# A change to a kernel

A Trainium2 kernel in Tile. Each change is traced through the code before it is run; then its result is given, and at the end why.

## The inputs

From the reference program:

~~~python
D_MODEL = 1024
BATCH = 1
SEQ = 1024
DEPTH = 1
CHUNK = 64
Q_BLOCK = 128
EPS = 1e-6
MLA_HEADS = 8
QK_NOPE = 64
QK_ROPE = 32
QK_HEAD = QK_NOPE + QK_ROPE
V_HEAD = 64
Q_LORA = 256
KV_LORA = 128
ROPE_THETA = 10000.0
LRU_WIDTH = 1024
LRU_BLOCKS = 8
LRU_BW = LRU_WIDTH // LRU_BLOCKS
CONV_WIDTH = 4
LRU_C = 8.0
PEER_HEADS = 8
N_KEYS = 128
N_EXPERTS = N_KEYS * N_KEYS
PEER_DKEY = 256
PEER_HALF = PEER_DKEY // 2
PEER_TOPK = 16
TOKEN_BLOCK = 128
IN_COLS = Q_LORA + KV_LORA + QK_ROPE + 2 * LRU_WIDTH + 2 * D_MODEL
IN_SPLITS = [Q_LORA, Q_LORA + KV_LORA, Q_LORA + KV_LORA + QK_ROPE,
             Q_LORA + KV_LORA + QK_ROPE + LRU_WIDTH,
             Q_LORA + KV_LORA + QK_ROPE + 2 * LRU_WIDTH]
kernel_name = "hybrid_mla_rglru_peer_chunk_causal"
~~~

The reference program's inputs, by name, type and shape:

~~~text
x: float32 [1, 1024, 1024]
c: float32 [1, 1024]
positions: int32 [1, 1024]
w_ada: float32 [1, 1024, 6144]
b_ada: float32 [1, 6144]
norm1_g: float32 [1, 1024]
w_in: float32 [1, 1024, 4512]
q_a_norm_g: float32 [1, 256]
w_uq: float32 [1, 256, 768]
kv_a_norm_g: float32 [1, 128]
w_ukv: float32 [1, 128, 1024]
q_norm_g: float32 [1, 96]
k_norm_g: float32 [1, 96]
w_o_attn: float32 [1, 512, 1024]
conv_w: float32 [1, 4, 1024]
conv_b: float32 [1, 1024]
w_rg: float32 [1, 8, 128, 128]
b_rg: float32 [1, 1024]
w_ig: float32 [1, 8, 128, 128]
b_ig: float32 [1, 1024]
lru_lambda: float32 [1, 1024]
w_o_lru: float32 [1, 1024, 1024]
w_out: float32 [1, 1024, 1024]
norm2_g: float32 [1, 1024]
w_query: float32 [1, 1024, 2048]
sub_keys: float32 [1, 8, 2, 128, 128]
expert_u: float32 [1, 16384, 1024]
expert_v: float32 [1, 16384, 1024]
~~~

## The kernel

This version passes the check below. Parts that the changes do not touch are left out, as marked.

~~~python
import math
from contextlib import ExitStack
import numpy as np
import concourse.bass as bass
import concourse.tile as tile
from concourse import mybir
F32 = mybir.dt.float32
F32R = mybir.dt.float32r
I32 = mybir.dt.int32
BF16 = mybir.dt.bfloat16
U32 = mybir.dt.uint32
AF = mybir.ActivationFunctionType
ALU = mybir.AluOpType
AX = mybir.AxisListType
S, D, T, H = 1024, 1024, 512, 8
# ... lines 16 to 27 stand in the diff
RATE = 0.91
PREP = 12
# ... lines 30 to 44 left out
class Slices:
    def __init__(self, pool):
        self.pool, self.at, self.big = pool, 1024, None
# ... lines 48 to 54 stand in the diff
        return t.rearrange("p (a b) -> p a b", a=shape[1]) if len(shape) == 3 else t
class Pair:
    def __init__(self, a, b, tags):
        self.a, self.b, self.tags = a, b, tags
    def tile(self, shape, dt, tag, name, bufs=None):
        kw = {} if bufs is None else dict(bufs=bufs)
        return (self.b if tag in self.tags else self.a).tile(shape, dt, tag=tag, name=name, **kw)
class Builder:
    def __init__(self, ctx, tc, I, out, dbg=None, stop=None):
        self.ctx, self.tc, self.nc, self.I, self.out = ctx, tc, tc.nc, I, out
# ... lines 65 to 67 left out
        self.cp = enter(tc.tile_pool(name="consts", bufs=1))
# ... lines 69 to 75 stand in the diff
    def split(self, hi, lo, src, eng=None):
        self.nc.scalar.copy(hi, src)
        (eng or self.nc.vector).tensor_tensor(lo, src, b32(hi), op=ALU.subtract)
    def mm3(self, out, lh, ll, rh, rl, start, stop):
        nc = self.nc
        nc.tensor.matmul(out, lh, rh, start=start, stop=False)
        nc.tensor.matmul(out, lh, rl, start=False, stop=False)
# ... lines 83 to 89 stand in the diff
        wt = self.fp.tile([128, 2, cols], F32R, tag="whl", bufs=2, name="whl")
        self.split(wt[:, 0, :], wt[:, 1, :], raw, eng)
        return wt
    def rsqrt(self, pool, v, n, name):
# ... lines 94 to 96 left out
        nc.vector.tensor_single_scalar(t.bitcast(I32), v.bitcast(I32), 1, op=ALU.logical_shift_right)
        nc.vector.tensor_scalar(y.bitcast(I32), t.bitcast(I32), -1, 0x5F3759DF, op0=ALU.mult, op1=ALU.add)
        for _ in range(4):
            nc.vector.tensor_tensor(t, y, y, op=ALU.mult)
            nc.vector.scalar_tensor_tensor(t, t, -0.5, v, op0=ALU.mult, op1=ALU.mult)
# ... lines 102 to 107 stand in the diff
        if name in self.dbg:
            self.nc.sync.dma_start(self.dbg[name], ap)
    def consts(self):
        nc, cp, I = self.nc, self.cp, self.I
        self.cst = cp.tile([128, 528], F32, name="cst")
        nc.sync.dma_start(self.cst, I["cst"])
        self.ident = self.cst[:, 0:128]
        self.iota = self.cst[:, 128:256]
        self.iob = cp.tile([128, 16], BF16, name="iob")
        nc.vector.tensor_copy(self.iob, self.iota[:, 0:16])
        self.invf = self.cst[:, 256:272]
        self.mask = self.cst[0:1, 272:528].rearrange("p (a b) -> p a b", a=2)
        self.cols = cp.tile([128, 104], F32, name="cols")
        nc.sync.dma_start(self.cols, I["cols"])
# ... lines 122 to 128 left out
    def ada_start(self):
        nc, cp = self.nc, self.cp
        c = self.cols[:, 0:8]
        self.cs = cs = cp.tile([128, 8], F32, name="cs")
# ... lines 133 to 136 left out
        self.A = cp.tile([128, 2, 8], F32, name="Acol")
        self.B = [self.modT[:, 0:8], self.modT[:, 24:32]]
    def ada(self, g):
        nc, fp, I = self.nc, self.fp, self.I
        t = {}
        def step(dk, h):
            if dk == 0 and h == 0:
# ... lines 144 to 150 stand in the diff
                nc.tensor.matmul(t["ps"][32 * n:32 * n + 1, :], self.cs[:, dk:dk + 1], w[:, m * 512:(m + 1) * 512],
                                 start=(dk == 0), stop=(dk == 7), tile_position=(0, 32 * n))
        def whole(dk):
            if dk == 0:
                t["ps"] = self.psum([128, 512], "ps_ada")
            w = self.b8([128, 2048], F32, "wada")
# ... lines 157 to 163 left out
        def end():
# ... lines 165 to 186 left out
    def prep(self, ap):
        nc, I = self.nc, self.I
# ... lines 189 to 197 left out
        big = 12582912.0
        nc.vector.tensor_scalar(kk, ang2, 1.0 / TWO_PI, big, op0=ALU.mult, op1=ALU.add)
        nc.vector.tensor_scalar(kk, kk, big, None, op0=ALU.subtract)
# ... lines 201 to 216 left out
        gr = ap.tile([128, 2, 32], F32, name="gr")
# ... lines 218 to 236 left out
        nc.vector.tensor_scalar(k8, k8, big, None, op0=ALU.subtract)
# ... lines 238 to 268 left out
    def normalise(self, xs, junk):
        nc, fp = self.nc, self.fp
        ss = fp.tile([128, 4], F32, tag="ss", bufs=2, name="ss")
        for i, x in enumerate(xs):
            nc.scalar.activation(junk(i), x, AF.Square, accum_out=ss[:, i:i + 1])
        nc.vector.tensor_scalar(ss, ss, 1.0 / D, EPS, op0=ALU.mult, op1=ALU.add)
        rs = self.rsqrt(fp, ss, 4, "rsn")
        for i, x in enumerate(xs):
            nc.vector.tensor_scalar(x, x, rs[:, i:i + 1], None, op0=ALU.mult)
    def transposed(self, xs, k, hs, eng=None, p=None):
        nc, fp = self.nc, self.fp
# ... lines 280 to 297 left out
    def b8(self, shape, dt, name):
        return self.fp.tile(shape, dt, tag="b8", bufs=10, name=name)
    def four(self, name):
        return [self.b8([128, 4, 512], F32R, name) for _ in range(4)]
# ... lines 302 to 304 left out
    def head(self, p):
        nc, I, fp = self.nc, self.I, self.fp
        t0 = p * T
        s = self.heads_of[p] = {}
        eng = nc.gpsimd if p else None
# ... lines 310 to 320 stand in the diff
            for j, t in enumerate(s["hT"]):
# ... lines 322 to 324 left out
        def project(u):
            if u == 0:
                s["ps"] = [self.psum([128, 416], "ps_c") for _ in range(4)]
# ... lines 328 to 352 left out
        def turn(i):
            if p == 0:
                self.pump(EARLY[1])
            cl = s.pop(("cl", i))
# ... lines 357 to 361 left out
            self.rope(s["kr"][:, i, :].rearrange("p (a b) -> p a b", a=2)[:, None, :, :],
# ... lines 363 to 369 stand in the diff
            self.split(w[:, 0, :], w[:, 1, :], raw)
# ... lines 371 to 376 left out
        st = [load, start] + [put(dk) for dk in range(early)]
        if p == 0:
            st += self.ada(0)
        st += [lambda: s.update(hT=self.four("hT"))]
        for dk in range(8):
            st += [put(dk + early)] if dk + early < 8 else []
# ... lines 383 to 389 left out
    def part(self, p):
        nc, I, fp = self.nc, self.I, self.fp
# ... lines 392 to 407 left out
        rec = self.lru(p, hs, gb)
        if self.stop == "lru":
# ... lines 410 to 412 left out
        if self.stop == "merge":
            return
        self.ffn_in(p, yT)
    def attention(self, p):
        nc, I, fp = self.nc, self.I, self.fp
        s = self.heads_of.pop(p)
        clT, kr, krs = s["clT"], s["kr"], s["krs"]
        wq, wkv = s["wq"], s["wkv"]
        qs = [self.b8([128, 2, 8, 96], F32, "qn") for _ in range(2)]
        ks = [self.b8([128, 2, 8, 96], F32, "kn") for _ in range(2)]
        vn = self.b8([128, 4, 512], F32, "vn")
        rq = fp.tile([128, 4, 8], F32, tag="rq", bufs=2, name="rq")
        def block(i):
            q, k = qs[i // 2][:, i % 2, :, :], ks[i // 2][:, i % 2, :, :]
            cs = slice(i * 128, (i + 1) * 128)
            pq = [self.psum([128, 4, 96], "ps_q") for _ in range(2)]
# ... lines 429 to 432 left out
            pk = [self.psum([128, 4, 128], "ps_kv") for _ in range(2)]
# ... lines 434 to 448 left out
            for hf in range(2):
# ... lines 450 to 453 left out
                nc.scalar.copy(vn[:, i, hf * 256:(hf + 1) * 256].rearrange("p (a b) -> p a b", a=4), pk[hf][:, :, 64:128])
# ... lines 455 to 458 left out
        attn = self.b8([128, 4, 512], F32R, "attnh"), self.b8([128, 4, 512], F32R, "attnl")
        nk = 4 * (p + 1)
        heads = {}
        def keys(h, blocks):
            t = heads.setdefault(h, {})
# ... lines 464 to 470 stand in the diff
                        t["vold"] = fp.tile([128, 4, 128], F32, tag="vold", bufs=2, name="vold")
                        nc.sync.dma_start(t["vold"], self.d_v[:, :, h * 64:h * 64 + 128])
                    else:
                        t["vold"] = heads[h - 1]["vold"]
            for i in blocks:
                cs = slice(i * 128, (i + 1) * 128)
                nc.tensor.transpose(t["pq"][:, cs], qs[i // 2][:, i % 2, h, :], self.ident)
                nc.tensor.transpose(t["pk"][:, cs], ks[i // 2][:, i % 2, h, :], self.ident)
            if 3 in blocks:
                nc.scalar.copy(t["q"], t.pop("pq"))
                nc.scalar.activation(t["k"][:, p * 512:(p + 1) * 512], t.pop("pk"), AF.Copy, scale=self.gqk)
                if p == 0:
                    nc.sync.dma_start(self.d_k[h], t["k"][:, 0:512])
        def values(h, i, P):
            t = heads[h]
            hp = h // 2
# ... lines 487 to 491 left out
            for b in range(0, n, 4):
                w = min(4, n - b) * 128
                pt = self.psum([128, 512], "ps_pT")
                for kb in range(b, min(b + 4, n)):
                    nc.tensor.transpose(pt[:, (kb - b) * 128:(kb - b + 1) * 128], P[:, kb * 128:(kb + 1) * 128], self.ident)
                pT = fp.tile([128, 512], F32, tag="t2", name="PT")
                nc.scalar.copy(pT[:, :w], pt[:, :w])
                pTs.append(pT)
            def mix():
                for kb in range(n):
                    v = t["vold"][:, kb, :] if kb < p * 4 else vn[:, kb - p * 4, hp * 128:(hp + 1) * 128]
                    nc.tensor.matmul(t["o"][:, qc], v, pTs[kb // 4][:, (kb % 4) * 128:(kb % 4 + 1) * 128],
                                     start=(kb == 0), stop=(kb == n - 1))
                if i == 3:
                    r = slice((h % 2) * 64, (h % 2) * 64 + 64)
                    self.split(attn[0][r, hp, :], attn[1][r, hp, :], t["o"][r, :])
# ... lines 508 to 510 left out
        for i in range(1, 4):
            if p == 0:
                self.pump(EARLY[2])
            block(i)
            keys(0, [i - 1])
        if p == 0:
            self.pump(EARLY[3])
# ... lines 518 to 522 left out
        for u in range(len(units) + lag + 1):
            if u < len(units):
# ... lines 525 to 527 left out
                probs[u] = self.softmax(p, i, heads[h]["q"], heads[h]["k"], rq[:, i, h:h + 1])
            if 0 <= u - lag < len(units):
                mixes[u - lag] = values(*units[u - lag], probs.pop(u - lag))
            if 0 <= u - lag - 1 < len(units):
                mixes.pop(u - lag - 1)()
            self.pump(self.rate["unit"][p])
# ... lines 534 to 536 left out
        return attn
# ... lines 538 to 544 stand in the diff
        sp = []
        for n, (a, b) in enumerate(pcs):
            ps = self.psum([128, 512], "ps_s")
            last = b == C
            nc.tensor.matmul(ps[:, :b - a], qT[:, i * 128:(i + 1) * 128], kT[:, a:b], start=True, stop=not last)
# ... lines 550 to 556 left out
        nm = fp.tile([128, 1], F32, tag="nm", bufs=4, name="nm")
# ... lines 558 to 580 left out
    def sum3(self, ps, terms):
        nc = self.nc
        for n, (lh, ll, rh, rl) in enumerate(terms):
            nc.tensor.matmul(ps, lh, rh, start=(n == 0), stop=False)
            nc.tensor.matmul(ps, lh, rl, start=False, stop=False)
        for n, (lh, ll, rh, rl) in enumerate(terms):
            st = nc.tensor.matmul(ps, ll, rh, start=False, stop=(n == len(terms) - 1))
        return st
    def lru(self, p, hs, gb):
        nc, I, fp = self.nc, self.I, self.fp
        cols = self.cols
        rec = self.four("rec")
        rs = self.acc8(rec)
# ... lines 594 to 604 stand in the diff
        def conv(n):
# ... lines 606 to 613 left out
            nc.scalar.activation(xc, ps, AF.Identity, scale=cols[:, 24 + 24 + n:25 + 24 + n], bias=cols[:, 56 + n:57 + n])
            for k in range(3):
                nc.vector.scalar_tensor_tensor(xc, xb[:, k:k + 512], cols[:, 24 + k * 8 + n:25 + k * 8 + n], xc,
                                               op0=ALU.mult, op1=ALU.add)
        def gates(n):
            m = n % G
            _, rr, uu, bx = grp[n // G]
            xc = xcs.pop(n)
            wr = fp.tile([128, 2, 128], F32, tag="wr", bufs=2, name="wr")
# ... lines 623 to 632 left out
        def scan(g):
            ge, rr, uu, bx = grp.pop(g)
# ... lines 635 to 638 left out
            nc.vector.scalar_tensor_tensor(uu, rr, 1.0, uu, op0=ALU.add, op1=ALU.mult)
            nc.vector.tensor_tensor(bx, bx, uu, op=ALU.mult)
            for m in range(G):
                n = g * G + m
                hh = uu[:, m, :]
                nc.vector.tensor_tensor_scan(hh, rr[:, m, :], bx[:, m, :], self.carry[:, n:n + 1],
                                             op0=ALU.mult, op1=ALU.add)
                nc.vector.tensor_copy(self.carry[:, n:n + 1], hh[:, 511:512])
            nc.vector.tensor_tensor(uu, uu, ge, op=ALU.mult)
            for m in range(G):
                hi, lo = rs(g * G + m)
                self.split(hi, lo, uu[:, m, :])
        for g in range(8 // G):
# ... lines 652 to 665 stand in the diff
    def merge_a(self, p, hs, attn):
        nc, I, fp = self.nc, self.I, self.fp
        at = lambda k: (attn[0][:, k, :], attn[1][:, k, :])
        yf = [self.b8([128, 4, 512], F32, "yf") for _ in range(2)]
        for m in range(8):
# ... lines 671 to 675 left out
            self.lin(ppa, wt, at, 4)
# ... lines 677 to 683 stand in the diff
        def gb(m, take=False):
# ... lines 685 to 688 left out
            return done.pop(m) if take else None
        return gb
    def merge_b(self, p, gb, rec, yf):
        nc, I, fp = self.nc, self.I, self.fp
        for m in range(8):
# ... lines 694 to 698 left out
            nc.scalar.activation(sg, gb(m, True), AF.Sigmoid)
# ... lines 700 to 706 stand in the diff
        ys = self.acc8(yT)
# ... lines 708 to 711 left out
    def bcast_row(self, dst, k):
        self.nc.sync.dma_start(dst, self.d_mod[k * 8:(k + 1) * 8, :].rearrange("a b -> (a b)")[None, :].to_broadcast([128, 1024]))
    def ffn_in(self, p, ys):
        nc, I, fp = self.nc, self.I, self.fp
# ... lines 716 to 722 stand in the diff
        self.bcast_row(rows[:, 0, :], 2)
        if p + 1 < NT:
            self.ahead = self.head(p + 1)
        fill = lambda n: [self.ahead.pop(0)() for _ in range(min(n, len(self.ahead)))]
        for cq in range(4):
            fill(FILL[cq])
            wts = [self.weight(I["w_out"][cq][:, u * 1024:(u + 1) * 1024], 1024) for u in range(2)]
            for i in range(4):
# ... lines 731 to 736 left out
                tz = fp.tile([128, 256], F32, tag="t2", name="tz")
# ... lines 738 to 751 stand in the diff
            if dk < 8:
# ... lines 753 to 755 left out
        gb = [i for i in range(4) if p * 4 + i in GATHER]
        def gathered(c):
            r2 = rows2[0]
            if c == 3:
                self.bcast_row(r2[:, 0, :], 4)
                self.bcast_row(r2[:, 1, :], 3)
                nc.sync.dma_start(rows[:, 1, :], I["norm2_g"][None, :].to_broadcast([128, 1024]))
                nc.vector.scalar_tensor_tensor(r2[:, 0, :], r2[:, 0, :], 1.0, rows[:, 1, :], op0=ALU.add, op1=ALU.mult)
            for i in gb[(c - 4) // 2:(c - 4) // 2 + 1] if c >= 4 and c % 2 == 0 else ():
                nc.vector.tensor_tensor(xs[i], xs[i], r2[:, 0, :], op=ALU.mult)
                nc.vector.tensor_tensor(xs[i], xs[i], r2[:, 1, :], op=ALU.add)
                nc.sync.dma_start(self.d_h2[t0 + i * 128:t0 + (i + 1) * 128, :], xs[i])
        rows2 = [self.b8([128, 2, 1024], F32, "rows2")] if gb else []
        for i in range(4):
            if p * 4 + i in DENSE:
                d = DENSE.index(p * 4 + i) * 128
                for j, t in enumerate(h2):
                    nc.sync.dma_start(self.d_h2T[j // 2, :, (j % 2) * 4:(j % 2) * 4 + 4, d:d + 128],
                                      b32(t[:, :, i * 128:(i + 1) * 128]))
        if p == 1:
# ... lines 776 to 783 stand in the diff
            wt = self.weight(I["w_query"][c], 1024, eng=nc.gpsimd if p == 0 else None)
            ps = self.psum([128, 512], "ps_qr")
            self.lin(ps, wt, h2s)
            qTs[c] = fp.tile([128, 512], F32, tag="t2", name="qrT")
# ... lines 788 to 794 stand in the diff
                nc.tensor.matmul(pc[:, i, :], qT[:, i * 128:(i + 1) * 128], sk, start=True, stop=True)
            sc = fp.tile([128, 4, 128], F32, tag="t2", name="sc")
            nc.scalar.copy(sc, pc)
# ... lines 798 to 809 stand in the diff
            if c:
                score(c - 1)
            if c and c % 4 == 0 and soon:
                for _ in range(3 + (c == 4)):
# ... lines 814 to 827 stand in the diff
        nc.vector.max_index(pos[:, 0:8], best[:, 0:8], v)
# ... lines 829 to 831 left out
    def gv(self, shape, dt, name):
# ... lines 833 to 839 stand in the diff
                return self.gv(shape, dt, name)
            return (self.gp if late else self.fp).tile(shape, dt, tag=tag, bufs=bufs, name=name)
# ... lines 842 to 849 left out
                                    op=ALU.add)
# ... lines 851 to 859 stand in the diff
                st, it = self.routes[tb]
            t["stv"], t["it"] = st.rearrange("p (a b) c -> p a b c", b=2), it
            t["cand"] = new("ra", [128, 8, NC], F32, "cand")
            t["itb"] = new("rs", [128, 8, 2, 16], BF16, "itb", 2)
            if late:
                pairs(0, 8)
                names()
            M = new("rb", [128, 8, 128], F32, "rM")
            U = new("rc", [128, 3, 128], U32, "rU")
# ... lines 869 to 873 left out
        def weights():
# ... lines 875 to 883 left out
            nc.vector.scalar_tensor_tensor(e, q, 9.0, r, op0=ALU.is_equal, op1=ALU.mult)
            nc.vector.tensor_tensor(r, r, e, op=ALU.subtract)
            ab = t["ab"] = new("rs", [128, 2, 128], BF16, "ab", 2)
            nc.vector.tensor_scalar(a, q, -1.0, 0.0, op0=ALU.add, op1=ALU.max)
            nc.vector.tensor_tensor(ab[:, 0, :], a, e, op=ALU.add)
            nc.vector.tensor_scalar(a, q, 1.0, 8.0, op0=ALU.is_equal, op1=ALU.mult)
            nc.vector.tensor_tensor(ab[:, 1, :], a, r, op=ALU.add)
            sm = qf[:, 0, 0:8]
            nc.vector.tensor_reduce(sm, W, axis=AX.X, op=ALU.add)
# ... lines 893 to 899 stand in the diff
            nc.vector.tensor_tensor(e4, e4, t["itb"][:, :, w, None, :].to_broadcast([128, 8, 16, 16]), op=ALU.mult)
            for n in (8, 4, 2):
                nc.vector.tensor_tensor(eq[:, :, 0:n], eq[:, :, 0:n], eq[:, :, n:2 * n], op=ALU.add)
            nc.vector.tensor_tensor(t["ij"][:, w, :, None], eq[:, :, 0:1], eq[:, :, 1:2], op=ALU.add)
        def end():
            W2 = t["W"].rearrange("p a b -> p (a b)")
            if f"E{tb}" in self.dbg:
                ee = t["a"]
                nc.vector.scalar_tensor_tensor(ee, t["ij"][:, 0, :], 128.0, t["ij"][:, 1, :], op0=ALU.mult, op1=ALU.add)
                self.show(f"E{tb}", ee.rearrange("p (a b) -> p a b", a=8))
# ... lines 910 to 917 stand in the diff
                nc.vector.tensor_copy(g["ei"], E)
# ... lines 919 to 921 left out
        def turn():
            g = self.blocks[tb]
            pt = self.psum([128, 128], "ps_eT")
            nc.tensor.transpose(pt, g.pop("E"), self.ident)
            nc.vector.tensor_copy(g["eT"], pt)
        tops = [lambda h=h: top(h) for h in range(8)]
        if not late:
            for h in (6, 4, 2, 0):
# ... lines 930 to 949 stand in the diff
                                               op1=ALU.add, accum_out=g["act"][:, s:s + 1])
        def end():
            nc.scalar.activation(g["act"], g["act"], AF.Gelu_apprx_tanh)
# ... lines 953 to 966 stand in the diff
                v = vs[n] = self.gv([128, 1024], F32, "g_v")
                st = nc.gpsimd.indirect_dma_start(out=v[:], out_offset=None, in_=I["expert_v"],
                                             in_offset=bass.IndirectOffsetOnAxis(ap=g["eT"][:, t:t + 1], axis=0))
                self.after(st, self.mark)
                if n % 16 == 0:
                    z = zs[n // 16] = gp.tile([128, 4, 4 * 32], F32, tag="gz", bufs=2, name="g_z")
                    self.after(nc.vector.memset(z, 0.0), self.mark)
                    nc.vector.tensor_copy(z[:, :, r:r + 3 * 33 + 1:33], g["wT"][:, :, r:r + 4])
            n -= GV - 1
            if n >= 0 and n % 4 == 0:
                r = n // 4
                v4 = [vs.pop(n + q) for q in range(4)]
                for hf in range(2):
                    for q in range(4):
                        nc.tensor.matmul(g["y"][q * 32:(q + 1) * 32, hf * 512:(hf + 1) * 512],
# ... lines 982 to 988 stand in the diff
        return [f for _, f in sorted(at, key=lambda x: x[0])]
    def finish(self, pool, tb, y, tag, bufs):
        nc = self.nc
# ... lines 992 to 998 stand in the diff
        nc, fp = self.nc, self.fp
        t = {}
        def start():
            ij, W = self.chosen
            pt = self.psum([128, 3, 128], "ps_ch")
            for k, x in enumerate((ij[:, 0, :], ij[:, 1, :], W)):
                nc.tensor.transpose(pt[:, k, :], x, self.ident)
            t["ch"] = fp.tile([128, 3, 128], F32, tag="ch", bufs=1, name="ch")
            nc.scalar.copy(t["ch"], pt)
        def step(q):
            ch = t["ch"]
            if q % (GC // 4) == 0:
                t["st"] = [fp.tile([128, 64, GC], F32, tag="gs", bufs=2, name="gs") for _ in range(2)]
            B = fp.tile([128, 4, 128], F32, tag="t2", name="oneB")
            A = fp.tile([128, 4, 128], F32, tag="t2", name="oneA")
            iota = self.iota
            nc.vector.tensor_tensor(B, iota[:, None, :].to_broadcast([128, 4, 128]),
# ... lines 1016 to 1022 stand in the diff
                nc.tensor.matmul(ps[:, m, :], B[:, m, :], A[:, m, :], start=True, stop=True)
            k = q % (GC // 4) * 4
            for m in range(2):
                nc.scalar.copy(t["st"][m][:, :, k:k + 4].rearrange("p i t -> p t i"), ps[:, :, m * 64:(m + 1) * 64])
            if q % (GC // 4) == GC // 4 - 1:
                c = DENSE.index(tb) * (128 // GC) + q // (GC // 4)
                for m in range(2):
                    nc.sync.dma_start(self.d_G[c, :, m * 64:(m + 1) * 64, :], t["st"][m])
        return [start] + [lambda q=q: step(q) for q in range(32)]
    def after(self, st, prev, kind=mybir.DependencyClass.Sync):
        for o in prev:
            self.tc.add_manual_dep(st.ins, o.name, mybir.DependencyInfo(kind, mybir.DependencyReason.DATA),
                                   reason="order of the tables")
    def dense(self, da, db):
# ... lines 1037 to 1043 stand in the diff
            if state[1] > 0:
                self.mark = [st.ins]
                self.pump(FAST)
                state[1] -= FAST
                return
            state[0] += rate
            n = int(state[0])
            state[0] -= n
            self.pump(n)
# ... lines 1053 to 1059 stand in the diff
            raw = raws.pop(0) if raws else db.tile([128, 1024], F32, tag="raw", bufs=2, name="raw")
            nc.sync.dma_start(raw, src)
            return raw
        def load(src, pool, tag, bufs):
            raw = fetch(src)
            w = pool.tile([128, 2, 1024], F32R, tag=tag, bufs=bufs, name=tag)
            self.split(w[:, 0, :], w[:, 1, :], raw)
            return w
        def first(i):
            u = us.pop(i)
            a = acts[i] = a0.pop() if a0 else db.tile([128, TD], F32, tag="a", bufs=1, name="a")
            np_ = -(-TD // 512)
            for c in range(np_):
                cs = slice(c * TD // np_, (c + 1) * TD // np_)
                ps = self.psum([128, TD // np_], "ps_A")
                st = self.lin(ps, u, lambda dk: (part(0, dk)[:, cs], part(1, dk)[:, cs]))
# ... lines 1076 to 1079 left out
            Gs[g] = da.tile([128, TD // GC, hi - lo, GC], F32, tag="G", bufs=2, name="Gt")
# ... lines 1081 to 1091 left out
        def second(g):
            lo, hi = groups[g]
            for tb in range(NB):
                cs = slice(tb * 128, (tb + 1) * 128)
                for hf in range(2):
                    ds = slice(hf * 512, (hf + 1) * 512)
                    ps = self.psum([128, 512], "ps_y")
                    st = self.sum3(ps, [(Ws[i][:, 0, cs], Ws[i][:, 1, cs], Vs[i][:, 0, ds], Vs[i][:, 1, ds])
# ... lines 1100 to 1114 left out
        raws = [db.tile([128, 1024], F32, tag="raw", bufs=2, name="raw") for _ in range(2)]
# ... lines 1116 to 1120 left out
        us[0] = load(I["uT"][0], db, "u", 2)
        a0 = [db.tile([128, TD], F32, tag="a", bufs=1, name="a")]
        half(0, 1)
        yac += [acc(i) for i in range(4, NB)]
        for j in range(4):
            nc.sync.dma_start(b32(h2[j % 2][j // 2]), self.d_h2T[j % 2][:, (j // 2) * 4:(j // 2) * 4 + 4, :])
        factors(0)
# ... lines 1128 to 1141 stand in the diff
    def run(self):
# ... lines 1143 to 1146 left out
        self.routes, self.soon = {}, {}
        self.d_hT = [dr.tile([128, 4, 512], F32, name=f"d_hT{j}") for j in range(4)]
        self.d_v = dr.tile([128, 4, 512], F32, name="d_v")
        self.d_k = [dr.tile([96, 512], F32, name=f"d_k{j}") for j in range(8)]
        self.d_x1 = dr.tile([S, D], F32, name="d_x1")
        self.d_st = dr.tile([S // 128, 128, 2, 256], F32, name="d_st")
        self.d_h2 = dr.tile([S, D], F32, name="d_h2")
        self.d_h2T = dr.tile([2, 128, 8, TD], F32, name="d_h2T")
        self.d_G = dr.tile([TD // GC, 128, 128, GC], F32, name="d_G")
        with (tc.tile_pool(name="front_b", bufs=1, reuse_waits="tile") as fb,
              tc.tile_pool(name="front_a", bufs=9, reuse_waits="tile") as fa,
              tc.tile_pool(name="ps", bufs=8, space=bass.MemoryType.PSUM, reuse_waits="tile") as self.ps):
            self.fp = Pair(fa, fb, ("b8", "whl", "raw"))
            self.tab = self.fp.tile([128, 4, 8, 32], F32, tag="tab", bufs=1, name="tab")
            for p in range(NT):
                self.part(p)
                if self.stop and p == NT - 1:
# ... lines 1164 to 1190 stand in the diff
    f = {k: np.asarray(v) for k, v in inp.items()}
# ... lines 1192 to 1202 left out
    c["cols"] = np.ascontiguousarray(np.concatenate(
# ... lines 1204 to 1238 left out
~~~

## The check

Each version is built for the chip and then run in the instruction-level simulator with its race detector on. The run must end, and the outputs must be finite and agree with the reference within bounds. A version can fail by a data race, a semaphore race, a deadlock, NaN or inf, wrong values, a read of memory that it has not written, or a refusal by the build. The simulator fills memory that was never written with NaN and refuses most reads of bytes that still belong to an earlier tile. Tile gives a tile its slot at its first write; tiles of one tag take their slots in the order in which the code first writes them, while other ready work may be reordered; a deadlock over slots is found when the kernel is built.

## Change 1, to the kernel above

~~~diff
--- before.py
+++ after.py
@@ -16,12 +16,15 @@
 NT = S // T
 EPS = 1e-6
 NEG = -3.0e38
-GATHER = (5, 6, 7)
+GATHER = (0, 1, 6, 7)
+SOONER = tuple(b for b in GATHER if b < 4)
+LATER = tuple(b for b in GATHER if b >= 4)
 DENSE = tuple(b for b in range(S // 128) if b not in GATHER)
 TD = 128 * len(DENSE)
-GC = 32
-NGRP = 2
-GU, GV, WB = 4, 8, 3
+GC = 16
+NGRP = 4
+GU, GV, WB = 4, 8, 4
+GUF = 2
 FAST = 2
 AHEAD = 13
 IDLE = 6, 40, 2
@@ -48,7 +51,7 @@
     def tile(self, shape, dt, name):
         n = int(np.prod(shape[1:]))
         if self.at + n > 1024:
-            self.big, self.at = self.pool.tile([128, 1024], F32, tag="t4", bufs=9, name="small"), 0
+            self.big, self.at = self.pool.tile([128, 1024], F32, tag="t4", bufs=8, name="small"), 0
         t = self.big[:shape[0], self.at:self.at + n]
         self.at += n
         t = t if dt == F32 else t.bitcast(dt)
@@ -69,7 +72,8 @@
         self.dr = enter(tc.tile_pool(name="scratch", bufs=1, space=bass.MemoryType.DRAM))
         self.steps = []
         self.blocks = {tb: dict(tb=tb) for tb in GATHER}
-        self.rate = dict(unit=(1, 2), ma=3, lru=6, mb=2, z=4, q=2)
+        self.rate = dict(unit=(1, 3.6), w=(1.5, 3.6), z=(4, 8), q=(2, 4))
+        self.credit = 0.0
         self.mark, self.heads_of, self.ahead = [], {}, []
     def psum(self, shape, name):
         return self.ps.tile(shape, F32, tag="ps", name=name)
@@ -83,7 +87,7 @@
         return nc.tensor.matmul(out, ll, rh, start=False, stop=stop)
     def weight(self, src, cols, scale=None, eng=None):
         nc = self.nc
-        raw = self.fp.tile([128, cols], F32, tag="raw", bufs=3, name="wraw")
+        raw = self.fp.tile([128, cols], F32, tag="raw", bufs=2, name="wraw")
         nc.sync.dma_start(raw, src)
         if scale is not None:
             nc.vector.tensor_scalar(raw, raw, scale, None, op0=ALU.mult)
@@ -102,6 +106,9 @@
             nc.vector.scalar_tensor_tensor(y, t, 1.5, y, op0=ALU.add, op1=ALU.mult)
         return y
     def pump(self, n):
+        self.credit += n
+        n = int(self.credit + 1e-6)
+        self.credit -= n
         for _ in range(min(n, len(self.steps))):
             self.steps.pop(0)()
     def show(self, name, ap):
@@ -144,7 +151,7 @@
                 t["ps"] = self.psum([128, 512], "ps_ada")
                 t["b"] = fp.tile([128, 512], F32, tag="t2", name="brow")
                 nc.sync.dma_start(t["b"][0:128:32, :], I["b_ada"][g * 4:g * 4 + 4, :])
-            w = fp.tile([128, 1024], F32, tag="t4", bufs=9, name="wada")
+            w = fp.tile([128, 1024], F32, tag="t4", bufs=8, name="wada")
             nc.sync.dma_start(w, I["w_ada"][dk * 128:(dk + 1) * 128, g * 2048 + h * 1024:g * 2048 + (h + 1) * 1024])
             for m in range(2):
                 n = h * 2 + m
@@ -310,11 +317,11 @@
         def load():
             s["x"] = []
             for i in range(4):
-                x = fp.tile([128, 1024], F32, tag="t4", bufs=9, name="x")
+                x = fp.tile([128, 1024], F32, tag="t4", bufs=8, name="x")
                 nc.sync.dma_start(x, I["x"][t0 + i * 128:t0 + (i + 1) * 128, :])
                 s["x"].append(x)
         def start():
-            junk = [fp.tile([128, 1024], F32, tag="t4", bufs=9, name="junk") for _ in range(2)]
+            junk = [fp.tile([128, 1024], F32, tag="t4", bufs=8, name="junk") for _ in range(2)]
             self.normalise(s["x"], lambda i: junk[i % len(junk)])
             s["put"], s["take"] = self.transposed(s["x"], 0, lambda dk: self.acc8(s["hT"])(dk), eng)
         def store():
@@ -363,7 +370,7 @@
                       cl[:, 384:416].rearrange("p (a b) -> p a b", a=2)[:, None, :, :], 1, p * 4 + i, 1)
         def up(u):
             n = (768, 768, 1024)[u]
-            raw = fp.tile([128, n], F32, tag="raw", bufs=3, name="wupraw")
+            raw = fp.tile([128, n], F32, tag="raw", bufs=2, name="wupraw")
             nc.sync.dma_start(raw, I["w_uq"][u * 128:(u + 1) * 128, :] if u < 2 else I["w_ukv"])
             nc.vector.tensor_scalar(raw, raw, self.cols[:, 96 + u:97 + u], None, op0=ALU.mult)
             w = self.b8([128, 2, n], F32R, "wup")
@@ -464,7 +471,7 @@
             if 0 in blocks:
                 t["pq"], t["pk"] = self.psum([96, 512], "ps_qT"), self.psum([96, 512], "ps_kT")
                 t["q"] = fp.tile([96, 512], F32, tag="t2", name="qT")
-                t["k"] = fp.tile([96, 1024], F32, tag="t4", bufs=9, name="kT")
+                t["k"] = fp.tile([96, 1024], F32, tag="t4", bufs=8, name="kT")
                 if p:
                     nc.sync.dma_start(t["k"][:, 0:512], self.d_k[h])
                     if h % 2 == 0:
@@ -538,7 +545,7 @@
     def softmax(self, p, i, qT, kT, scale):
         nc, fp = self.nc, self.fp
         C = (p * 4 + i + 1) * 128
-        P = fp.tile([128, 1024], F32, tag="t4", bufs=9, name="P")
+        P = fp.tile([128, 1024], F32, tag="t4", bufs=8, name="P")
         pcs = [(0, min(C, 512))] + ([(512, C)] if C > 512 else [])
         mx = fp.tile([128, 2], F32, tag="mx", bufs=4, name="mx")
         sm = fp.tile([128, 2], F32, tag="sm", bufs=4, name="sm")
@@ -594,11 +601,12 @@
         G = 2
         grp, xcs = {}, {}
         def gate(g):
-            t = grp[g] = [fp.tile([128, G, 512], F32, tag="t4", bufs=9, name=nm) for nm in ("ge", "rr", "uu", "bx")]
+            t = grp[g] = [fp.tile([128, G, 512], F32, tag="t4", bufs=8, name=nm) for nm in ("ge", "rr", "uu", "bx")]
             for m in range(G):
                 wt = self.weight(I["w_in"][8 + g * G + m], 1024)
                 ps = self.psum([128, 512], "ps_g")
                 self.lin(ps, wt, hs)
+                self.pump(self.rate["w"][p])
                 nc.scalar.activation(t[0][:, m, :], ps, AF.Gelu_apprx_tanh)
                 if g:
                     gates(g * G - G + m)
@@ -652,14 +660,14 @@
             gate(g)
             for m in range(G):
                 conv(g * G + m)
+                self.pump(self.rate["w"][p])
             if g:
                 scan(g - 1)
-            self.pump(self.rate["lru"])
         for m in range(G):
             gates(8 - G + m)
             gb(m)
+            self.pump(self.rate["w"][p])
         scan(8 // G - 1)
-        self.pump(self.rate["lru"])
         if p == 1:
             self.show("rec0", b32(rec[1]))
         return rs
@@ -677,7 +685,7 @@
             sg = fp.tile([128, 512], F32, tag="t2", name="sg")
             nc.scalar.activation(sg, pga, AF.Sigmoid)
             nc.vector.tensor_tensor(yf[m // 4][:, m % 4, :], ppa, sg, op=ALU.mult)
-            self.pump(self.rate["ma"])
+            self.pump(1.5 * self.rate["w"][p])
         return yf
     def gate_b(self, hs):
         done = {}
@@ -700,7 +708,7 @@
             nc.vector.tensor_tensor(sg, ppb, sg, op=ALU.mult)
             y = yf[m // 4][:, m % 4, :]
             nc.vector.tensor_tensor(y, y, sg, op=ALU.add)
-            self.pump(self.rate["mb"])
+            self.pump(2 * self.rate["w"][p])
         if p == 1:
             self.show("yT", yf[1])
         yT = self.four("yT")
@@ -716,7 +724,7 @@
         t0 = p * T
         xs = []
         for i in range(4):
-            x = fp.tile([128, 1024], F32, tag="t4", bufs=9, name="x1")
+            x = fp.tile([128, 1024], F32, tag="t4", bufs=8, name="x1")
             nc.sync.dma_start(x, I["x"][t0 + i * 128:t0 + (i + 1) * 128, :])
             xs.append(x)
         rows = self.b8([128, 2, 1024], F32, "rows")
@@ -738,14 +746,14 @@
                 co = slice(cq * 256, (cq + 1) * 256)
                 nc.vector.tensor_tensor(tz, ps, rows[:, 0, co], op=ALU.mult)
                 nc.vector.tensor_tensor(xs[i][:, co], xs[i][:, co], tz, op=ALU.add)
-            self.pump(self.rate["z"])
+            self.pump(self.rate["z"][p])
         for i in range(4):
             nc.sync.dma_start(self.d_x1[t0 + i * 128:t0 + (i + 1) * 128, :], xs[i])
         if p == 1:
             self.show("x1", xs[3])
         h2 = self.four("h2T")
         h2s = self.acc8(h2)
-        self.normalise(xs, lambda i: fp.tile([128, 1024], F32, tag="raw", bufs=3, name="junk"))
+        self.normalise(xs, lambda i: fp.tile([128, 1024], F32, tag="raw", bufs=2, name="junk"))
         put, take = self.transposed(xs, 1, h2s, p=p)
         fill(FILL[4])
         for dk in range(9):
@@ -776,8 +784,8 @@
             self.show("h2T", b32(h2[0][:, 0, :]))
         if self.stop == "h2":
             return
-        st = fp.tile([128, 4, 16, 16], F32, tag="t4", bufs=9, name="st")
-        it = fp.tile([128, 4, 16, 16], U32, tag="t4", bufs=9, name="it")
+        st = fp.tile([128, 4, 16, 16], F32, tag="t4", bufs=8, name="st")
+        it = fp.tile([128, 4, 16, 16], U32, tag="t4", bufs=8, name="it")
         qTs = {}
         ahead = len(self.ahead)
         def query(c):
@@ -788,7 +796,7 @@
             nc.scalar.copy(qTs[c], ps)
         def score(c):
             qT = qTs.pop(c)
-            sk = fp.tile([128, 128], F32, tag="sk", bufs=4, name="sk")
+            sk = fp.tile([128, 128], F32, tag="sk", bufs=2, name="sk")
             nc.sync.dma_start(sk, I["sub_keys"][c])
             pc = self.psum([128, 4, 128], "ps_sc")
             for i in range(4):
@@ -798,12 +806,8 @@
             for i in range(4):
                 w2 = fp.tile([128, 128], F32, tag="wk", bufs=2, name="wk")
                 self.top16(sc[:, i, :], w2, st[:, i, c, :], it[:, i, c, :])
-        late = [i for i in range(4) if p * 4 + i in GATHER]
-        for i in range(4):
-            if i not in late:
-                self.routes[p * 4 + i] = st[:, i], it[:, i]
-        soon = [] if 0 in late else self.route(p * 4)[0]
-        self.soon[p * 4] = soon
+        self.routes[p * 4] = st[:, 0], it[:, 0]
+        soon = self.soon[p * 4] = self.routed(p * 4)
         for c in range(17):
             if c < 16:
                 query(c)
@@ -814,14 +818,12 @@
                     soon.pop(0)()
             if gb:
                 gathered(c)
-            self.pump(self.rate["q"])
+            self.pump(self.rate["q"][p])
             while len(self.ahead) > max(ahead * (AHEAD - 1 - c) // AHEAD, 0):
                 self.ahead.pop(0)()
-        if late:
-            a, b = late[0], late[-1] + 1
-            d = self.d_st[p * 4 + a:p * 4 + b].rearrange("t p k c -> p k t c")
-            nc.gpsimd.dma_start(d[:, 0], st[:, a:b].rearrange("p i a b -> p i (a b)"))
-            nc.gpsimd.dma_start(d[:, 1], it[:, a:b].rearrange("p i a b -> p i (a b)").bitcast(F32))
+        d = self.d_st[p * 4 + 1:p * 4 + 4].rearrange("t p k c -> p k t c")
+        nc.sync.dma_start(d[:, 0], st[:, 1:4].rearrange("p i a b -> p i (a b)"))
+        nc.sync.dma_start(d[:, 1], it[:, 1:4].rearrange("p i a b -> p i (a b)").bitcast(F32))
     def top16(self, v, w2, best, pos):
         nc = self.nc
         nc.vector.max(out=best[:, 0:8], in_=v)
@@ -833,7 +835,7 @@
         return self.gp.tile(shape, dt, tag="gv", bufs=GV, name=name)
     def route(self, tb):
         nc = self.nc
-        late = tb in GATHER
+        late = tb in LATER
         t = {}
         def new(tag, shape, dt, name, bufs=1):
             if late and tag != "rs":
@@ -851,9 +853,11 @@
         def names():
             nc.vector.tensor_copy(t["itb"].rearrange("p a b c -> p (a b) c"), t["it"])
         def start():
-            if late:
-                sit = self.gv([128, 2, 256], F32, "sit")
-                self.after(nc.sync.dma_start(sit, self.d_st[tb]), self.mark)
+            if tb not in self.routes:
+                sit = new("sit", [128, 2, 256], F32, "sit")
+                dma = nc.sync.dma_start(sit, self.d_st[tb])
+                if late:
+                    self.after(dma, self.mark)
                 st, it = sit[:, 0, :].rearrange("p (a b) -> p a b", b=16), \
                     sit[:, 1, :].bitcast(U32).rearrange("p (a b) -> p a b", b=16)
             else:
@@ -893,7 +897,7 @@
             nc.vector.reciprocal(sm, sm)
             nc.vector.tensor_tensor(W, W, sm[:, :, None].to_broadcast([128, 8, 16]), op=ALU.mult)
         def pick(w):
-            eq = new("raw", [128, 128, 16], BF16, "eq", 3)
+            eq = new("raw", [128, 128, 16], BF16, "eq", 2)
             nc.vector.tensor_tensor(eq, self.iob[:, None, :].to_broadcast([128, 128, 16]),
                                     t["ab"][:, w, :, None].to_broadcast([128, 128, 16]), op=ALU.is_equal)
             e4 = eq.rearrange("p (h k) c -> p h k c", h=8)
@@ -910,8 +914,9 @@
                 self.show(f"W{tb}", t["W"])
             if tb in GATHER:
                 g = self.blocks[tb]
-                for n, dt in (("w", F32), ("ei", I32), ("eT", I32)):
-                    g[n] = self.gp.tile([128, 128], dt, tag="g_" + n, bufs=3, name="g_" + n)
+                for n, dt in (("w", F32), ("ei", I32)):
+                    g[n] = (self.gp if late else self.fp).tile([128, 128], dt, tag="g_" + n, bufs=2 if late else 1, name="g_" + n)
+                g["eT"] = self.kept(g, [128, 128], I32, "eT")
                 nc.vector.tensor_copy(g["w"], W2)
                 E = t["ij"][:, 0, :]
                 nc.vector.scalar_tensor_tensor(E, E, 128.0, t["ij"][:, 1, :], op0=ALU.mult, op1=ALU.add)
@@ -930,20 +935,37 @@
                 tops.insert(h, lambda h=h: pairs(h, h + 2))
             tops.append(names)
         return [start] + tops + [weights] + [lambda w=w: pick(w) for w in range(2)] + [end], turn
+    def kept(self, g, shape, dt, name):
+        tb = g["tb"]
+        return self.cp.tile(shape, dt, name=f"{name}{tb}") if tb in SOONER else \
+            self.gp.tile(shape, dt, tag="g_" + name, bufs=2, name="g_" + name)
+    def routed(self, tb):
+        st, turn = self.route(tb)
+        return st + [turn] if tb in SOONER else st
+    def after_part(self, p):
+        tbs = [tb for tb in range(p * 4, p * 4 + 4) if tb not in LATER]
+        rt = {tb: self.soon.pop(tb) if tb in self.soon else self.routed(tb) for tb in tbs}
+        side = [rt[tb] + self.table(tb) for tb in tbs if tb in DENSE]
+        for tb in tbs:
+            if tb in SOONER:
+                self.steps += rt[tb] + self.merge(self.gather_u(self.blocks[tb]), side.pop(0))
+        self.steps += sum(side, [])
     def gather_u(self, g):
-        nc, gp, I = self.nc, self.gp, self.I
+        nc, I = self.nc, self.I
         us = {}
+        sooner = g["tb"] in SOONER
+        gp, GUN = (self.fp, GUF) if sooner else (self.gp, GU)
         def start():
             g["h2"] = gp.tile([128, 1024], F32, tag="gh", bufs=1, name="g_h2")
             nc.sync.dma_start(g["h2"], self.d_h2[g["tb"] * 128:(g["tb"] + 1) * 128, :])
             g["act"] = gp.tile([128, 128], F32, tag="g_act", bufs=1, name="g_act")
         def step(s):
             if s < 128:
-                u = us[s] = gp.tile([128, 1024], F32, tag="gu", bufs=GU, name="g_u")
+                u = us[s] = gp.tile([128, 1024], F32, tag="gu", bufs=GUN, name="g_u")
                 st = nc.gpsimd.indirect_dma_start(out=u[:], out_offset=None, in_=I["expert_u"],
                                              in_offset=bass.IndirectOffsetOnAxis(ap=g["ei"][:, s:s + 1], axis=0))
                 self.after(st, self.mark)
-            s -= GU - 1
+            s -= GUN - 1
             if s >= 0:
                 u = us.pop(s)
                 nc.vector.tensor_tensor_reduce(out=u, in0=u, in1=g["h2"], scale=1.0, scalar=0.0, op0=ALU.mult,
@@ -953,14 +975,15 @@
             nc.vector.tensor_tensor(g["act"], g["act"], g["w"], op=ALU.mult)
             pt = self.psum([128, 128], "ps_gw")
             nc.tensor.transpose(pt, g["act"], self.ident)
-            g["wT"] = gp.tile([128, 4, 32], F32, tag="g_wT", bufs=2, name="g_wT")
+            g["wT"] = self.kept(g, [128, 4, 32], F32, "wT")
             nc.vector.tensor_copy(g["wT"], pt.rearrange("p (a b) -> p a b", a=4))
-            g["y"] = self.pg.tile([128, 1024], F32, name="g_y")
-        return [start] + [lambda s=s: step(s) for s in range(128 + GU - 1)] + [end]
+        return [start] + [lambda s=s: step(s) for s in range(128 + GUN - 1)] + [end]
     def gather_v(self, g):
         nc, gp, I = self.nc, self.gp, self.I
         vs, zs = {}, {}
         def step(n):
+            if n == 0:
+                g["y"] = self.pg.tile([128, 1024], F32, name="g_y")
             if n < 128:
                 r, q = n // 4, n % 4
                 t = q * 32 + r
@@ -982,7 +1005,7 @@
                                          zs[n // 16][:, q, (r % 4) * 32:(r % 4 + 1) * 32],
                                          v4[q][:, hf * 512:(hf + 1) * 512],
                                          start=(r == 0), stop=(r == 31), tile_position=(0, q * 32))
-        return [lambda n=n: step(n) for n in range(128 + GV - 4)] + [lambda: self.finish(gp, g["tb"], g["y"], "gv", GV)]
+        return [lambda n=n: step(n) for n in range(128 + GV - 4)] + [lambda: self.finish(gp, g["tb"], g.pop("y"), "gv", GV)]
     @staticmethod
     def merge(a, b):
         at = [((k + 0.5) / len(c), f) for c in (a, b) for k, f in enumerate(c)]
@@ -992,7 +1015,8 @@
         gr = pool.tile([128, 1024], F32, tag=tag, bufs=bufs, name="fin_g")
         x = pool.tile([128, 1024], F32, tag=tag, bufs=bufs, name="fin_x")
         nc.sync.dma_start(x, self.d_x1[tb * 128:(tb + 1) * 128, :])
-        nc.vector.tensor_tensor(gr, y, self.gate2, op=ALU.mult)
+        self.bcast_row(gr, 5)
+        nc.vector.tensor_tensor(gr, y, gr, op=ALU.mult)
         nc.vector.tensor_tensor(gr, gr, x, op=ALU.add)
         nc.sync.dma_start(self.out[tb * 128:(tb + 1) * 128, :], gr)
     def table(self, tb):
@@ -1016,7 +1040,7 @@
                                     ch[:, 1, q * 4:q * 4 + 4, None].to_broadcast([128, 4, 128]), op=ALU.is_equal)
             for m in range(4):
                 n = q * 4 + m
-                nc.vector.tensor_scalar(A[:, m, :], iota, ch[:, 0, n:n + 1], ch[:, 2, n:n + 1], op0=ALU.is_equal,
+                nc.gpsimd.tensor_scalar(A[:, m, :], iota, ch[:, 0, n:n + 1], ch[:, 2, n:n + 1], op0=ALU.is_equal,
                                         op1=ALU.mult)
             ps = self.psum([128, 4, 128], "ps_G")
             for m in range(4):
@@ -1037,7 +1061,7 @@
         nc, I, tc = self.nc, self.I, self.tc
         NB = TD // 128
         groups = [(g, min(g + NGRP, 128)) for g in range(0, 128, NGRP)]
-        points = (128 * 2 + len(groups) * NB) * RATE
+        points = (128 * -(-TD // 512) + len(groups) * NB) * RATE
         rate = (len(self.steps) - self.fast) / (points - self.fast / FAST)
         state = [0.0, self.fast]
         def pump(i, st):
@@ -1053,7 +1077,6 @@
             self.mark = [st.ins]
         started = set()
         us, acts, Ws, Vs, Gs = {}, {}, {}, {}, {}
-        self.gate2 = self.gp.tile([128, 1024], F32, name="gate2")
         def part(j, dk):
             return h2[j][dk // 4][:, dk % 4, :]
         def fetch(src):
@@ -1128,14 +1151,12 @@
         for i in range(128 + 1):
             if i + 1 < 128:
                 us[i + 1] = load(I["uT"][i + 1], db, "u", 2)
-            if i == 2:
-                self.bcast_row(self.gate2, 5)
             if i < 128:
                 first(i)
             if i % NGRP == 0 and i or i == 128:
                 second((i - 1) // NGRP)
             if i < 128:
-                Vs[i] = load(I["expert_v"][i * 128:(i + 1) * 128, :], da, "v", NGRP + 1)
+                Vs[i] = load(I["expert_v"][i * 128:(i + 1) * 128, :], da, "v", NGRP)
                 weigh(i)
         for n in range(NB):
             self.finish(db, DENSE[n], yac[n], "raw", 2)
@@ -1164,27 +1185,25 @@
                     return
                 if self.stop:
                     continue
-                for tb in range(p * 4, p * 4 + 4):
-                    if tb in DENSE:
-                        self.steps += (self.soon[tb] if tb in self.soon else self.route(tb)[0]) + self.table(tb)
+                self.after_part(p)
             self.pump(1 << 30)
         with (tc.tile_pool(name="dense_b", bufs=1, reuse_waits="tile") as db,
               tc.tile_pool(name="dense_a", bufs=1, reuse_waits="tile") as da,
               tc.tile_pool(name="gather", bufs=1, reuse_waits="tile") as self.gp,
               tc.tile_pool(name="pg", bufs=1, space=bass.MemoryType.PSUM, reuse_waits="tile") as self.pg,
               tc.tile_pool(name="psd", bufs=6, space=bass.MemoryType.PSUM, reuse_waits="tile") as self.ps):
-            turns, idle = [], [lambda: None]
-            self.steps += idle * IDLE[2]
-            for tb in GATHER:
+            idle = [lambda: None]
+            turns = []
+            for tb in LATER:
                 st, turn = self.route(tb)
-                self.steps += [f for g in st[:4] + turns + st[4:] for f in [g] + idle]
+                self.steps += st[:4] + turns + st[4:]
                 turns = [turn]
             self.steps += idle * IDLE[0] + turns
             self.fast = len(self.steps)
-            us = [self.gather_u(self.blocks[tb]) for tb in GATHER]
+            us = [self.gather_u(self.blocks[tb]) for tb in LATER]
             vs = [self.gather_v(self.blocks[tb]) for tb in GATHER]
-            for b in range(len(GATHER) + 1):
-                self.steps += self.merge(us[b] if b < len(GATHER) else [], vs[b - 1] if b else idle * IDLE[1])
+            for n, v in enumerate(vs):
+                self.steps += self.merge(us[n] if n < len(us) else [], v)
             self.dense(da, db)
             self.pump(1 << 30)
 def _layout(inp):
~~~

### Trace

1. The diff in order.
   - Constants: GATHER becomes (0,1,6,7), SOONER (0,1), LATER (6,7), so DENSE is (2,3,4,5) and TD goes 640 to 512. GC goes 32 to 16, NGRP 2 to 4, WB 3 to 4; GUF is 2.
   - `t4` 9 to 8, `raw` 3 to 2, `sk` 4 to 2.
   - Rates become per-part and fractional; `pump` keeps `self.credit`; lru pumps in other places, merge_a and merge_b by other amounts.
   - `ffn_in`: `routes` only for tile p*4, `soon` always, the other three go to `d_st` on the sync queue.
   - `route`: `late` means LATER; new tag `sit`; `g_w` and `g_ei` may lie in the front pool; `eT` and `wT` go through `kept`.
   - `after_part` queues route, gather_u and table; gather_u takes `self.fp` and GUN.
   - `g_y` moves to gather_v; `finish` loads its own gate row; `gate2` goes.
   - `table`: A moves to GpSimd. `dense`: points, and `v` bufs NGRP. `run`: new step lists.

2. Pump. `self.credit += n; n = int(self.credit + 1e-6); self.credit -= n`. At 3.6 the counts are 3, 4, 4, 3, 4. With `1 << 30` the count exceeds the list and `min` caps it, so both drains still drain. Keys `ma`, `lru`, `mb` disappear, and each printed user of them is replaced by `w`. In part 0, lru now pumps 18 x 1.5 = 27 (was 30), merge_a 8 x 2.25 = 18 (was 24), merge_b 8 x 3 = 24 (was 16): 69 against 70 before `ffn_in`. One step fewer matters only if the first part's queue ended exactly there. The queue's filling is left out, but about 32 units come on top, and the ada lists are likely far shorter.

3. Pump inside `gate`, between `self.lin(ps, wt, hs)` and the activation. Does a held bank deadlock with the steps? Route, gather and table steps each finish with their own PSUM tile: `ps_G` is copied in the same step, `ps_gw` in `end`. One held `ps_g`, the later `gb` tiles and one step's tile are well below 8. Closed.

4. Route of tiles 0 to 3. A non-late list is start, 8 tops, 4 pairs, names, weights, 2 picks, end: 18, and `turn` makes 19 for SOONER. `soon` pops 4+3+3+3 = 13 at c = 4, 8, 12, 16, leaving 6. `after_part(0)` pops that remainder for tile 0. Tiles 1, 2, 3 are absent from `self.routes`, so start reads `self.d_st[tb]`. The writer is `self.d_st[p * 4 + 1:p * 4 + 4]`, rows 1 to 3, issued before the list is queued. Part 1 writes 5 to 7, read by 5 (front) and 6, 7 (late). The DRAM tile is tracked. Each read has its writer.

5. Order of the queue: rt0, merge(u0, route2+table2), rt1, merge(u1, route3+table3). `g_w`, `g_ei`, `g_act`, `gh` have one slot each. Could route 1 overwrite `g_w` of block 0? Its `end` follows all of u0, whose last step reads `g["w"]`. Dense routes skip `if tb in GATHER`. `self.chosen` is used by one table at a time, in list order. Closed.

6. Could part 1's `soon` (route 4) collide with an unfinished route 3 in one-slot tags? gather_u has 1+129+1 = 131 steps, a side list 18+33 = 51. The queue is 6+182+19+182 = 389. Part 1 pumps at least 32 x 3.6 = 115 in units, 43 in merge_a, 65 in lru, 58 in merge_b, 32 in z: 313, and c = 0 to 3 add 16. Route 3 ends near 207 + 0.35 x 182 = 271. It is finished before c = 4, as is table 3's read of `self.chosen`.

7. d_h2. `gb` for p=0 is [0,1]. `gathered` writes xs[0] at c=4 and xs[1] at c=6, after `self.bcast_row(r2...)` at c=3. gather_u(0) starts from a queue built after the part. Order holds.

8. t4 with 8 slots, part 0 c-loop. xs[0] and xs[1] now live to c=4 and 6. With st, it and head(1)'s four x that is 2+2+4 = 8, exactly full. Head's `start` needs two junk tiles. If it runs at c=0, before st is written, 2+4+2 = 8 also fits. If it runs at c=1 or later before the xs are released, 10 are wanted. FILL is left out, so which case holds is not printed; a slot deadlock stays possible here. In lru, ge(g) is written beside the four of g-1, while rr, uu, bx of g come one group later, since `gates(g * G - G + m)` belongs to the group before; peak 5. In part 1's attention `it` is freed after `names`, the first queued step, earlier than before.

9. b8, 10 slots. Part 0 now adds `rows2` and keeps `rows` to c=3: h2T 4, hT 4, rows and rows2 give 10. A `wup` tile must then come after c=3 or after hT's last use; the order inside head is left out. Tight, not shown to fail.

10. Front space. Saved: t4 4 KiB, raw 4, sk 1, gs (64x16x4 = 4 KiB, twice, was 8 twice) 8: 17. Added: sit 2, gh 4, gu 8, g_act, g_w, g_ei 1.5, and four 0.5 KiB const tiles 2: 17.5. Net growth is 0.5 KiB. The total cannot be formed.

11. Dense space: `v` 24 to 32 KiB, G 10 to 16, W 15 to 16 if its hidden tile is [128,2,TD]; h2 40 to 32, one yac less (4), gate2 less (4), gather names less. It does not grow.

12. `v` bufs NGRP = 4: at i=4, `second(0)` is called before `Vs[4] = load(...)`, so four are live and the fifth write waits on readers already emitted. At i=128 `second(31)` takes 124 to 127. Ws has four of four likewise. `range(4, NB)` is empty at NB=4; np_ is 1 and [128,512] F32 is one bank.

13. Late steps: 13 + 14 + 6 + 1 = 34 fast ones, then merges u6/v0, u7/v1, v6, v7. `wT` and `eT` of 0 and 1 lie in consts under their own names, written in the front; those of 6 and 7 have two slots. `g["y"]` is allocated in v's step 0 and popped in its finish before the next v, so one pair of banks suffices; 2+6 banks = 8.

14. `finish`: `self.bcast_row(gr, 5)` fills gr from `d_mod` before the multiply reads it in place. For gathers y is in PSUM on VectorE with gr in SBUF, one PSUM input, as the Trainium skill's PSUM page requires.

15. `nc.gpsimd.tensor_scalar(A...)`: iota, ch and A are SBUF tiles, and `ch` is a copy out of PSUM. The skill's rule that GpSimd cannot touch PSUM is kept. The matmul reading A waits on it through Tile.

16. Weighing. Names, DRAM order, PSUM and dense rings close. The riskiest new accesses are the late reads of xs[0], xs[1] with 8 `t4` slots; the sums 2+4+2 and 2+2+4 meet the limit exactly if `start` precedes st. No printed line shows a failure, so a pass is forecast, with a deadlock over slots as the main alternative.

Verdict before the run: it passes the check (chance of passing: 66 in 100).

### Result

The version deadlocked.

~~~text
DeadlockException: Deadlock detected!
Tile sk_4477 (needed by I-4478, InstDMACopy from kernel.py::800) is waiting for a slot of tag 'sk' (without tag= or offset=, a tile's tag is its name) of pool 'front_a' (bufs=2); all of that tag's slots are held by sk_4335, sk_4408.
Tile vold_6691 (needed by I-6692, InstDMACopy from kernel.py::479) is waiting for a slot of tag 'vold' (without tag= or offset=, a tile's tag is its name) of pool 'front_a' (bufs=2); all of that tag's slots are held by vold_5826, vold_6223.
Tile wr_9392 (needed by I-9393, InstDMACopy from kernel.py::631) is waiting for a slot of tag 'wr' (without tag= or offset=, a tile's tag is its name) of pool 'front_a' (bufs=2); all of that tag's slots are held by wr_9146, wr_9204.
Tile junk_3810 (needed by I-3813, InstActivation from kernel.py::280) is waiting for a slot of tag 't4' of pool 'front_a' (bufs=8); all of that tag's slots are held by x1_3548, x1_3550, x1_3552, x1_3554, x_3558, x_3560, x_3562, x_3564.
If the tiles on a line above must be live at the same time, raise bufs= for their tag or give some of them another tag.
  line 1254, in kernel: with tile.TileContext(nc) as tc, ExitStack() as ctx:
~~~

## Trying a fix

The last line of the message carries the fault: junk_3810 needs a `t4` slot, and all 8 are held by four `x1` and four `x`. Step 8 counts two `x1` beside four `x` and two `junk`, but all four `x1` are still held. In `ffn_in` the `x1` loads come first, then `load` of `head(1)`, then `start` likely inside the `cq` loop. With 9 slots one was spare: `junk[0]` serves tiles 0 and 2, frees it, then `junk[1]` takes it. `bufs=8` leaves none. The head's `put` steps need normalised `x`; their PSUM tiles likely stand before those that finish `x1`, which closes the cycle. The `sk`, `vold` and `wr` lines then look like followers. The scratch needs a slot outside `t4`; `raw` already serves `x1` this way, without new space.

~~~diff
--- before.py
+++ after.py
@@ -322,5 +322,5 @@
                 s["x"].append(x)
         def start():
-            junk = [fp.tile([128, 1024], F32, tag="t4", bufs=8, name="junk") for _ in range(2)]
+            junk = [fp.tile([128, 1024], F32, tag="raw", bufs=2, name="junk") for _ in range(2)]
             self.normalise(s["x"], lambda i: junk[i % len(junk)])
             s["put"], s["take"] = self.transposed(s["x"], 0, lambda dk: self.acc8(s["hT"])(dk), eng)
~~~

A `raw` slot is freed by the split of an earlier weight, and the junk needs only loaded `x`, so normalising `head(1)` no longer waits on `x1`. In `t4`, 4+4 fit; later xs[0], xs[1], four `x`, `st` and `it` make 8 at most. `raw` keeps its size. What remains open is `b8`: `rows`, `rows2`, four `h2T` and four `hT` make 10, and a `wup` placed early could block there. The front space total is also unseen. A pass is somewhat likelier than not. Chance of passing: 62 in 100.

The patched version passed the check.

The run confirms that moving the head's scratch to `raw` cures the deadlock for the check, with `t4` still at 8; it was not run on a chip. The PSUM order of the `put` steps, marked likely, guesses at left-out lines and stays unproven. The `sk`, `vold` and `wr` lines were followers: the patch leaves their `bufs` alone and the build now passes. "The last line of the message" is false: the junk line is the fourth `Tile` line, and two lines follow it. The scratch gives up a ring separate from the weights, with which it now shares two slots.

## Why change 1 failed

The rule comes from the message: a tile waits for its first write until a slot of its own tag is free. It is a deadlock only where no holder's release can run before that write, because each lies behind that write or behind another write that is stuck. A ninth slot protected these lines before the change. One spare slot was enough for both scratch tiles, because nothing reads the scratch and the first can be freed before the second is written.

On a chip. The build stops while the instructions are being ordered, so no program exists and nothing reaches a chip.

The trace in hindsight. Step 8 reached the right tag and the right stuck code, but counted at the wrong place. It took `xs[0]` and `xs[1]` alone as live and placed `start` at c=0 or later. The printed `for cq in range(4):` with `fill(FILL[cq])` lets head steps run earlier, while `self.normalise(xs, ...)` still stands below the loop.

Its demand for two junk slots at once was also unproved, since the two tiles can take turns in one slot.

Step 16 then noted that the sums "meet the limit exactly" and forecast a pass, although the `cq` loop, where four `x1` and four `x` already fill the tag, had not been counted. Step 2 also has a slip that does not bear on the fault: at 3.6 `pump` runs 3, 4, 3, 4, 4 steps, not 3, 4, 4, 3, 4; the total of 18 over five calls is the same.

Step 9 called `b8` tight without showing a failure; the patched version passes with it as it stood.

To carry over. When a change lowers `bufs` of a shared tag, or lets its tiles live longer, count the live tiles at every point where interleaved steps may run, such as each `fill` call, and not only in the loop that the change edits.
